# A change to a kernel

A Trainium2 kernel in Tile. Each change is traced through the code before it is run; then its result is given, and at the end why.

## The inputs

From the reference program:

~~~python
D_MODEL = 1024
BATCH = 1
SEQ = 256
DEPTH = 1
CHUNK = 64
PLE_DIM = 256
EPS = 1e-6
D_SGU = 1024
SGU_BLOCK = 128
SGU_HEADS = 8
SGU_HEAD_DIM = D_SGU // SGU_HEADS
D_CONV = 1024
CONV_WIDTH = 31
D_POOL = 1024
POOL_WINDOWS = (2, 4, 8, 16)
POOL_GROUPS = len(POOL_WINDOWS)
POOL_GROUP_DIM = D_POOL // POOL_GROUPS
N_BRANCH = 3
D_IN = 2 * D_SGU + 2 * D_CONV + D_POOL + N_BRANCH * D_MODEL
SPLITS = (2 * D_SGU, 2 * D_SGU + 2 * D_CONV, 2 * D_SGU + 2 * D_CONV + D_POOL)
D_FF = -(-8 * D_MODEL // (3 * 256)) * 256
DEPTH_2 = 2
N_MIXERS = 2
N_RET_LAYERS = (DEPTH_2 + 1) // 2
N_MLA_LAYERS = DEPTH_2 // 2
DN_ALPHA = (2.0 * DEPTH_2) ** 0.25
DN_BETA = (8.0 * DEPTH_2) ** -0.25
LN_EPS = 1e-5
ROPE_BASE = 10000.0
RET_HEADS = 4
RET_DK = D_MODEL // RET_HEADS
RET_DV = 2 * RET_DK
RET_HK = RET_HEADS * RET_DK
RET_HV = RET_HEADS * RET_DV
RET_IN = 2 * RET_HK + 2 * RET_HV
RET_CHUNK = 128
MLA_HEADS = 8
MLA_NOPE = 128
MLA_ROPE = 64
MLA_VDIM = 128
MLA_Q_RANK = 384
def setup_inputs(seed=0):
    out = dict(first_inputs(seed))
    for name, value in second_inputs(seed + 1).items():
        if name != "x":
            out[name + "_2"] = value
    return out
def setup_inputs(seed=0):
    import zlib
    import numpy as np
    out = dict(_drawn_inputs(seed))
    spreads = {}
    factors = {'g_sgu_v': 3.093,
     'b_sgu_v': 7.964,
     'b_dw': 3.241,
     'b_conv_ln': 7.104,
     'ret_gn_g_2': 8.0,
     'ret_gn_b_2': 8.0,
     'mla_q_norm_2': 8.0,
     'mla_kv_norm_2': 8.0,
     'peer_u_2': 2.939}
    for name, (base, spread) in spreads.items():
        noise = np.random.default_rng([zlib.crc32(name.encode()), seed]).standard_normal(out[name].shape)
        drawn = base * np.exp(spread * noise) if base else spread * noise
        out[name] = __import__('jax').numpy.asarray(drawn.astype(out[name].dtype))
    for name, factor in factors.items():
        out[name] = (out[name] * factor).astype(out[name].dtype)
    return out
~~~

## The kernel

This version passes the check below. Parts that the changes do not touch are left out, as marked.

~~~python
import math
from contextlib import ExitStack
import numpy as np
import concourse.bass as bass
import concourse.tile as tile
from concourse import mybir
from concourse._compat import with_exitstack
F32 = mybir.dt.float32
F32R = mybir.dt.float32r
F16 = mybir.dt.float16
I32 = mybir.dt.int32
U32 = mybir.dt.uint32
# ... lines 13 to 15 left out
P = 128
T = 256
D = 1024
KD = D // P
# ... lines 20 to 25 left out
PLAN = [
# ... lines 27 to 32 left out
    ("m_in", 8, 704), ("m_uqr", 3, 512), ("m_uqn", 3, 1024), ("m_kn", 2, 1024),
# ... lines 34 to 57 left out
C1 = float(np.float32(6.28125))
C2 = float(np.float32(0.0019350051879882812))
C3 = float(np.float32(TWO_PI - C1 - C2))
# ... lines 61 to 63 left out
BUD = {"w_conv": 1.25, "w_pin": 1.5, "w_u": 1.5, "w_v": 1.5, "w_gate": 2.4, "w_sgo": 0.9, "w_pgr": 0.0, "w_po": 0.9}
# ... lines 65 to 76 left out
def fused_kernel(ctx: ExitStack, tc: tile.TileContext, a: dict, out: bass.AP):
# ... lines 78 to 116 left out
    def issue_hi(limit):
        while st["hi"] < min(limit, len(units)):
# ... lines 119 to 121 left out
            if (n, i) not in F4:
                hi = wst.tile([P, 1024], F32R, tag="whi", name=f"whi{j}", bufs=AHEAD + 1)
                nc.scalar.activation(out=hi[:, :c], in_=raws[j][:, :c], func=AF.Copy)
# ... lines 125 to 141 left out
    def pump(budget):
        if not bg:
            return
        st["credit"] = min(st["credit"] + budget, 2.0)
# ... lines 146 to 161 left out
                    next(g)
                except StopIteration:
                    gens.remove(g)
                    if g in bg:
                        bg.remove(g)
    def take(name, i):
        j = st["use"]
        assert units[j][:2] == (name, i), (units[j], name, i)
        issue_split(j + 1)
        st["use"] += 1
        return splits.pop(j)
    def weight(name, i, budget=0.0):
        issue_split(st["use"] + 1 + AHEAD)
        w = take(name, i)
        pump(budget)
        return w
    def run_ahead(n=AHEAD):
        issue_split(st["use"] + n)
    def bank(i):
        return ps_big.tile([P, 512], F32, tag=f"bank{i}", name=f"bank{i}")
    def mm3(ps, w, x, start, stop):
        nc.tensor.matmul(ps, w[0], x[0], start=start, stop=False, skip_group_check=True)
        nc.tensor.matmul(ps, w[0], x[1], start=False, stop=False, skip_group_check=True)
        nc.tensor.matmul(ps, w[1], x[0], start=False, stop=stop, skip_group_check=True)
    def steps(stages, n):
        for t in range(n + len(stages) - 1):
            for i, f in enumerate(stages):
                if 0 <= t - i < n:
                    f(t - i)
            yield
    def lin_fm(name, xhl, nk, nf, evac, k0=0, budget=0.0, head=0, produce=None, post=None, i0=0, f_base=0, x32=None):
        def x_of(k):
            return xhl[:, 0, k0 + k, :], xhl[:, 1, k0 + k, :]
        if head:
            ws = [take(name, i0 + i) for i in range(head)]
            pss = [bank(i)[:, :T] for i in range(head)]
            stages = produce if isinstance(produce, list) else [produce] if produce else []
            pipe = steps(stages, nk)
            for _ in range(len(stages) + 1 if stages else 0):
                next(pipe)
            for k in range(nk):
                next(pipe, None)
                s = slice(k * P, (k + 1) * P)
                for i in range(head):
                    if len(ws[i]) == 1:
                        nc.tensor.matmul(pss[i], ws[i][0][:, s], x32[:, k0 + k, :], start=(k == 0), stop=(k == nk - 1), skip_group_check=True)
                    else:
                        mm3(pss[i], (ws[i][0][:, s], ws[i][1][:, s]), x_of(k), k == 0, k == nk - 1)
                if post:
                    post(k)
                if k == HS.get(name, nk - 1):
                    run_ahead(1)
            if post:
                post(None)
        w = None
        for f in range(head, nf):
            ps = ps_mm.tile([P, 512], F32, tag="mm", name="lps")
            for k in range(nk):
                t = f * nk + k
                if t % 8 == 0:
                    w = weight(name, i0 + t // 8, budget)
                s = slice((t % 8) * P, (t % 8 + 1) * P)
                if len(w) == 1:
                    nc.tensor.matmul(ps[:, :T], w[0][:, s], x32[:, k0 + k, :], start=(k == 0), stop=(k == nk - 1), skip_group_check=True)
                else:
                    mm3(ps[:, :T], (w[0][:, s], w[1][:, s]), x_of(k), k == 0, k == nk - 1)
                if t % 8 == 7:
                    issue_hi(st["use"] + 1 + AHEAD)
            if head and f == head:
                if post:
                    post(-1)
                for i in range(head):
                    evac(f_base + i, pss[i])
            evac(f_base + f, ps[:, :T])
    def tm_half(w, ps, o, xh, xl, ncol, first, last):
        n = min(512, ncol - o)
        nc.tensor.matmul(ps[:, :n], xh, w[0][:, o:o + n], start=first, stop=False, skip_group_check=True)
        nc.tensor.matmul(ps[:, :n], xh, w[1][:, o:o + n], start=False, stop=False, skip_group_check=True)
        nc.tensor.matmul(ps[:, :n], xl, w[0][:, o:o + n], start=False, stop=last, skip_group_check=True)
    def keep_warm(n):
# ... lines 242 to 248 stand in the diff
            w = take(name, i0 + k) if k < lead else weight(name, i0 + k, budget)
            if each:
                each(k)
            if mid and k == nk - 2:
                mid(psb)
            if after and k == nk - 1:
                table_ready()
# ... lines 256 to 262 stand in the diff
            keep_warm(warm)
        return psb
    def of_fm(xhl, k0=0):
        return lambda k, b: (xhl[:, 0, k0 + k, b * P:(b + 1) * P], xhl[:, 1, k0 + k, b * P:(b + 1) * P])
    def split_to(hi, lo, y):
        nc.scalar.activation(out=hi, in_=y, func=AF.Copy)
        nc.vector.tensor_tensor(out=lo, in0=y, in1=hi.bitcast(F32), op=ALU.subtract)
    def small(tag, n, dt=F32):
        return sm.tile([P, 8], dt, tag=tag, name=tag)[:, :n]
    def rstd_of(x, n):
        y, t = small("ry", n), small("rt", n)
        nc.vector.tensor_scalar(out=y.bitcast(I32), in0=x.bitcast(I32), scalar1=-0.5, scalar2=0x5F3759DF, op0=ALU.mult, op1=ALU.add)
        for _ in range(3):
            nc.vector.scalar_tensor_tensor(out=t, in0=y, scalar=-0.5, in1=y, op0=ALU.mult, op1=ALU.mult)
            nc.vector.tensor_tensor(out=t, in0=t, in1=x, op=ALU.mult)
            nc.vector.scalar_tensor_tensor(out=y, in0=t, scalar=1.5, in1=y, op0=ALU.add, op1=ALU.mult)
        return y
    nc.vector.memset(eps_t[:, 0:1], EPS1)
    nc.vector.memset(eps_t[:, 1:2], EPS2)
    def table_ready(func=AF.Sqrt):
        nc.scalar.activation(out=small("rt", 1), in_=eps_t[:, 0:1], func=func)
    def rstd_root(v, scale, eps, ahead=False):
        s, x = small("nm", 2), small("rx", 2)
        i = 0 if eps == EPS1 else 1
        nc.scalar.activation(out=s, in_=v, func=AF.Sqrt, scale=scale, bias=eps_t[:, i:i + 1])
        nc.vector.tensor_scalar(out=x, in0=v, scalar1=scale, scalar2=eps, op0=ALU.mult, op1=ALU.add)
        if ahead and GH:
            issue_hi(st["use"] + 3)
        return recip_root(s, x, 2)
    def recip_root(s, x, n):
        y, t = small("ry", n), small("rt", n)
        nc.vector.reciprocal(out=y, in_=s)
        nc.vector.scalar_tensor_tensor(out=t, in0=y, scalar=-0.5, in1=y, op0=ALU.mult, op1=ALU.mult)
        nc.vector.tensor_tensor(out=t, in0=t, in1=x, op=ALU.mult)
        nc.vector.scalar_tensor_tensor(out=y, in0=t, scalar=1.5, in1=y, op0=ALU.add, op1=ALU.mult)
        return y
    def ln_coeffs(rows, eps, root=False, ahead=False):
        return coeffs_of(ln_stats(rows), eps, root, ahead)
    def ln_stats(rows):
        bs = sm.tile([P, 2, 2, 6], F32, tag="bs", name="bs")
        mv = sm.tile([P, 2, 2], F32, tag="mv", name="mv")
        for b in range(2):
            for i, c in enumerate(rows[b]):
                nc.vector.bn_stats(out=bs[:, b, i, :], in_=c)
        for b in range(2):
            nc.vector.bn_aggr(out=mv[:, b, :], in_=bs[:, b, :len(rows[b]), :])
        return mv
    def coeffs_of(mv, eps, root=False, ahead=False):
        x, nm = small("rx", 2), small("nm", 2)
        if root:
            r = rstd_root(mv[:, :, 1], 1.0, eps, ahead)
        else:
            nc.vector.tensor_scalar(out=x, in0=mv[:, :, 1], scalar1=eps, scalar2=None, op0=ALU.add)
            r = rstd_of(x, 2)
        nc.vector.scalar_tensor_tensor(out=nm, in0=mv[:, :, 0], scalar=-1.0, in1=r, op0=ALU.mult, op1=ALU.mult)
        return r, nm
    def rms_coeff(rows, n, eps, junk):
        ss, x = sm.tile([P, 2, 2], F32, tag="ss", name="ss"), small("rx2", 2)
        for b in range(2):
            for i, c in enumerate(rows[b]):
                nc.scalar.activation(out=junk[:, :c.shape[-1]], in_=c, func=AF.Square, accum_out=ss[:, i, b:b + 1])
        if len(rows[0]) == 2:
            nc.vector.tensor_tensor(out=x, in0=ss[:, 0, :], in1=ss[:, 1, :], op=ALU.add)
        else:
            x = ss[:, 0, :]
        return rstd_root(x, 1.0 / n, eps, ahead=True)
    def transposes(src, k, ps):
        for b in range(2):
            nc.tensor.transpose(ps[:, b * P:(b + 1) * P], src[:, b, k * P:(k + 1) * P], ident)
    def ax():
        return ps_ax.tile([P, 512], F32, tag="ax", name="ax")
    def diags(r, pool):
        dgs = []
        for b in range(2):
            dg = pool.tile([P, P], F32, tag="dg", name="dg", bufs=2)
            nc.vector.tensor_scalar(out=dg, in0=ident, scalar1=r[:, b:b + 1], scalar2=None, op0=ALU.mult)
            dgs.append(dg)
        return dgs
    def spread(dgs, dst):
        ps = ax()
        for b in range(2):
            nc.tensor.matmul(ps[:, b * P:(b + 1) * P], ones, dgs[b], start=True, stop=True, skip_group_check=True)
        nc.vector.tensor_copy(out=dst, in_=ps[:, :T])
    def add_alpha_h(psb, h):
        for k in range(KD):
            for b in range(2):
                nc.tensor.matmul(psb[b][k // 4][:, (k % 4) * P:(k % 4 + 1) * P], h[:, k, b * P:(b + 1) * P], C("alphai"),
                                 start=False, stop=False, skip_group_check=True)
# ... lines 351 to 356 left out
    class LnTail:
        def __init__(self, y, g, b_, h, hl):
            self.y, self.g, self.b_, self.h, self.hl = y, g, b_, h, hl
        def after(self, psb):
            r, nm = ln_coeffs(psb, EPS2, root=True, ahead=True)
            for h in range(2):
                s_ = slice(512 * h, 512 * h + 512)
                nc.vector.tensor_scalar(out=self.y[:, 1, s_], in0=psb[1][h], scalar1=r[:, 1:2], scalar2=nm[:, 1:2], op0=ALU.mult, op1=ALU.add)
                nc.scalar.activation(out=self.y[:, 0, s_], in_=psb[0][h], func=AF.Identity, scale=r[:, 0:1], bias=nm[:, 0:1])
# ... lines 366 to 369 left out
        def split(self, k):
            if k in HA:
                nc.scalar.activation(out=self.hl[:, 0, k, :], in_=self.h[:, k, :], func=AF.Copy)
# ... lines 373 to 375 left out
    def sincos(ang, sn, cs, pool, n, c1=0.9, c2=1.2):
# ... lines 377 to 384 left out
        nc.vector.tensor_scalar(out=ang, in0=ang, scalar1=float(np.float32(3.1415925)), scalar2=float(np.float32(-3.1415925)), op0=ALU.min, op1=ALU.max)
# ... lines 386 to 416 left out
    def sq_mm(sq, k, ssp):
        for b in range(2):
            nc.tensor.matmul(ssp[:, b:b + 1], sq[:, b * P:(b + 1) * P], ones[:, 0:1], start=(k == 0 and b == 0), stop=(k == KD - 1),
                             skip_group_check=True)
# ... lines 421 to 433 left out
    for k in range(2):
        for b in range(2):
            nc.tensor.matmul(ssp[:, b:b + 1], gates[:, k, b * P:(b + 1) * P], ones[:, 0:1], start=(k == 0 and b == 0), stop=(k == 1),
                             skip_group_check=True)
# ... lines 438 to 443 left out
    def pr_x(k):
        nc.vector.scalar_tensor_tensor(out=hn32[:, k, :], in0=xT[:, k, :], scalar=V("g_mix_pre", k), in1=bA, op0=ALU.mult, op1=ALU.mult)
        nc.scalar.activation(out=hl[:, 0, k, :], in_=hn32[:, k, :], func=AF.Copy)
# ... lines 447 to 454 left out
    def tmp(pool, name):
        return pool.tile([P, T], F32, tag="sig", name=name, bufs=2)
    def ev_conv(f, ps):
        c = f // 2
        if f % 2 == 0:
            s = tmp(mx, "sig")
# ... lines 461 to 479 left out
    def conv_stats():
        bs = sm.tile([P, 32], F32, tag="cbs", name="cbs", bufs=1)[:, 0:24].rearrange("p (b g s) -> p b g s", b=2, g=2)
        for g in range(2):
# ... lines 483 to 486 left out
            for b in range(2):
# ... lines 488 to 492 left out
                nc.scalar.activation(out=acct[:, g, b, :], in_=ps, func=AF.Copy)
# ... lines 494 to 505 left out
    lin_fm("w_conv", hl, KD, 16, ev_conv, head=2, produce=[pr_x, pr_x2], budget=BUD["w_conv"], x32=hn32)
# ... lines 507 to 516 left out
    psb = lin_tm("w_pin", of_fm(hl), KD, budget=BUD["w_pin"])
    for b in range(2):
        for o in (0, 512):
            nc.scalar.activation(out=pin[:, b, o:o + 512], in_=psb[b][o // 512], func=AF.Copy)
# ... lines 521 to 523 left out
    lin_fm("w_u", hl, KD, 8, ev_u, budget=BUD["w_u"])
    psb = lin_tm("w_v", of_fm(hl), KD, budget=BUD["w_v"])
    v = mx.tile([P, 2, 1024], F32, tag="v", name="v")
    for b in range(2):
        for o in (0, 512):
            nc.scalar.activation(out=v[:, b, o:o + 512], in_=psb[b][o // 512], func=AF.Gelu_apprx_tanh)
    hl2 = mx.tile([P, 2, KD, T], F32R, tag="hl2", name="hl2")
    def sgu():
# ... lines 532 to 547 left out
        for h in range(8):
            ps = bank(2 + h % 2)
            for b in range(2):
                nc.tensor.matmul(ps[:, b * P:(b + 1) * P], v[:, b, h * P:(h + 1) * P], wsT[:, h, :], start=True, stop=True, skip_group_check=True)
            yield None
            t = tmp(mx, "sgt")
# ... lines 554 to 562 left out
    lin_fm("w_gate", hl, KD, 24, ev_gate, budget=BUD["w_gate"], x32=hn32)
    drain_bg(g_sgu)
    def mk_branch(gi, first, last=None):
        def ev(f, ps):
# ... lines 567 to 572 left out
            t = tmp(mx, "brt")
# ... lines 574 to 582 left out
    def ev_sgo(f, ps):
        br_s(f, ps)
        p2 = ax()
        s_ = slice(f * P, (f + 1) * P)
        nc.tensor.matmul(p2[:, 0:T], pin[:, 0, s_], band[:, f // 2, 0:T], start=True, stop=False, skip_group_check=True)
        nc.tensor.matmul(p2[:, P:T], pin[:, 1, s_], band[:, f // 2, T:T + P], start=False, stop=True, skip_group_check=True)
        nc.scalar.activation(out=hl3[:, 0, f, :], in_=p2[:, :T], func=AF.Copy)
        nc.vector.tensor_tensor(out=hl3[:, 1, f, :], in0=p2[:, :T], in1=hl3[:, 0, f, :].bitcast(F32), op=ALU.subtract)
    lin_fm("w_sgo", hl2, KD, 8, ev_sgo, budget=BUD["w_sgo"])
    hl4 = mx.tile([P, 2, KD, T], F32R, tag="hl2", name="hl4")
    def ev_pgr(c, ps):
        nc.scalar.activation(out=hl4[:, 0, c, :], in_=ps, func=AF.Copy, scale=V("s_pool", c))
        nc.vector.scalar_tensor_tensor(out=hl4[:, 1, c, :], in0=ps, scalar=V("s_pool", c), in1=hl4[:, 0, c, :].bitcast(F32),
                                       op0=ALU.mult, op1=ALU.subtract)
    for gi in range(4):
        for f in range(2):
            c = 2 * gi + f
            gp = bank(c % 4)[:, :T]
            for k in range(2):
# ... lines 602 to 604 left out
                s = slice((t % 8) * P, (t % 8 + 1) * P)
# ... lines 606 to 609 left out
    lin_fm("w_po", hl4, KD, 8, mk_branch(2, False), budget=BUD["w_po"])
# ... lines 611 to 614 left out
        ps = ax()
# ... lines 616 to 623 left out
    class RmsTail:
        def __init__(self, y, junk, g, h_in, h_out):
            self.y, self.junk, self.g, self.h_in, self.h_out = y, junk, g, h_in, h_out
        def after(self, psb):
            r = rms_coeff(psb, D, EPS1, self.junk)
            for h in range(2):
                s_ = slice(512 * h, 512 * h + 512)
                nc.vector.tensor_scalar(out=self.y[:, 1, s_], in0=psb[1][h], scalar1=r[:, 1:2], scalar2=None, op0=ALU.mult)
                nc.scalar.activation(out=self.y[:, 0, s_], in_=psb[0][h], func=AF.Copy, scale=r[:, 0:1])
# ... lines 633 to 641 left out
    lin_tm("w_out", of_fm(hl5), KD, after=rt1.after, warm=WRM)
# ... lines 643 to 645 left out
    def pr_ffn(k):
        nc.scalar.activation(out=hl[:, 0, k, :], in_=h1[:, k, :], func=AF.Copy, scale=V("g_ffn_pre", k))
# ... lines 648 to 665 left out
    def ev_ff(f, ps):
# ... lines 667 to 680 left out
        else:
            nc.vector.tensor_tensor(out=t, in0=t, in1=held["s"], op=ALU.mult)
            nc.scalar.activation(out=fhl[:, 0, j, :], in_=t, func=AF.Copy)
# ... lines 684 to 690 left out
    def tables():
# ... lines 692 to 701 left out
        yield from sincos(ang, sn, cs, ff, T)
# ... lines 703 to 716 left out
        for hd in range(5):
# ... lines 718 to 740 left out
    lin_tm("w_fo", of_fm(fhl), NFF, after=rt2.after, budget=1.2)
# ... lines 742 to 744 left out
    def ev_ple(i):
        nc.scalar.activation(out=pple[:, 2 * i:2 * i + 2, :].rearrange("p a t -> p (a t)"), in_=pps[i], func=AF.Copy)
    for f in range(8):
        for k in range(2):
# ... lines 749 to 754 left out
            s = slice((t % 8) * P, (t % 8 + 1) * P)
# ... lines 756 to 783 left out
    def ev_qk(f, ps):
        t = rt.tile([P, T], F32, tag="qkx", name="qkx", bufs=4)
        nc.scalar.activation(out=t, in_=ps, func=AF.Copy, scale=1.0 if f < 8 else 1.0 / 16.0)
# ... lines 787 to 838 left out
    for hf in range(2):
        psb = lin_tm("r_v", of_fm(hl), KD, i0=8 * hf, each=rv_each if hf else None)
        for b in range(2):
            for o in (0, 512):
                dst = vr[:, b, hf * 1024 + o:hf * 1024 + o + 512]
                if o == 0:
                    nc.scalar.activation(out=dst, in_=psb[b][o // 512], func=AF.Copy)
                else:
                    nc.vector.tensor_copy(out=dst, in_=psb[b][o // 512])
        if hf == 0:
            for hd in range(4):
                ps = ax()
                for mb in range(2):
                    for k in range(2):
                        nc.tensor.matmul(ps[:, mb * T:(mb + 1) * T], kr[:, 2 * hd + k, mb * P:(mb + 1) * P], qr[:, 2 * hd + k, :],
                                         start=(k == 0), stop=(k == 1), skip_group_check=True)
# ... lines 855 to 857 left out
        for hd, y0, at in RSCH:
# ... lines 859 to 861 left out
        for hd, y0, at in RSCH:
# ... lines 863 to 870 left out
    lin_tm("r_o", of_fm(yhl), 16, mid=lambda psb: add_alpha_h(psb, hre), after=lt.after, warm=WRM)
    NCAND = 80
    NEG = -3.0e38
    def peer(layer, hl, lt, hm, scope, after_of, mid_of=None, beside_v=()):
# ... lines 875 to 879 left out
        def open_x():
# ... lines 881 to 893 left out
            def scratch(shape, dt=F32):
                n = int(np.prod(shape))
# ... lines 896 to 903 left out
        def ev_q(f, ps):
# ... lines 905 to 909 left out
            nc.scalar.activation(out=q, in_=ps, func=AF.Copy)
# ... lines 911 to 917 left out
        def score(f):
            q = box.pop(("q", f))
            p2 = ax()
            for b in range(2):
                nc.tensor.matmul(p2[:, b * P:(b + 1) * P], q[:, b * P:(b + 1) * P], box["keys"][:, f, :], start=True, stop=True, skip_group_check=True)
            nc.scalar.activation(out=box["sc"][:, :, f, :], in_=p2[:, :T].rearrange("p (b k) -> p b k", b=2), func=AF.Copy)
            done["s"] = f + 1
        def topk():
# ... lines 926 to 953 left out
            for b in range(2):
# ... lines 955 to 964 left out
                for h0 in range(0, 8, 2):
# ... lines 966 to 973 left out
                    if h0 in (0, 4):
                        c = h0 // 4
                        nc.scalar.activation(out=big[2 * c], in_=tiv[:, :, c, :].unsqueeze(3).to_broadcast(B16), func=AF.Copy)
# ... lines 977 to 1017 left out
                bs = slice(b * P, (b + 1) * P)
                for i, dst in enumerate((i1h, i2h)):
                    nc.scalar.activation(out=dst[:, bs, :], in_=twice(ps[:, i * P:(i + 1) * P]), func=AF.Copy)
# ... lines 1021 to 1024 left out
            nc.vector.tensor_reduce(out=sm, in_=gt, axis=AX.X, op=ALU.add)
# ... lines 1026 to 1035 left out
            nc.scalar.activation(out=gh, in_=twice(ps[:, :T]), func=AF.Copy)
            nc.vector.tensor_tensor(out=gl, in0=twice(ps[:, :T]), in1=gh, op=ALU.subtract)
            yield 0.8
        lin_fm(f"p_q{layer}", hl, KD, 16, ev_q, head=2, produce=[lt.rows, lt.split], budget=1.2)
# ... lines 1040 to 1044 left out
        def g_onehot():
# ... lines 1046 to 1048 left out
            ts_ = slice(4 * n, 4 * n + 4)
# ... lines 1050 to 1061 left out
        def g_mm():
# ... lines 1063 to 1065 left out
            for j in range(4):
                s = slice(j * P, (j + 1) * P)
                nc.tensor.matmul(ps[:, s], oh_[:, j, :], o1[:, j, :], start=True, stop=False, skip_group_check=True)
                nc.tensor.matmul(ps[:, s], ol[:, j, :], o1[:, j, :], start=False, stop=True, skip_group_check=True)
            gps[n] = ps
            gst["mm"] += 1
        def g_evac():
            n = gst["ev"]
            ps = gps.pop(n).rearrange("p (t i) -> p i t", t=4)
            ts_ = slice(4 * n, 4 * n + 4)
# ... lines 1076 to 1078 left out
            if d < P:
                nc.scalar.activation(out=X[:, d:, ts_], in_=ps[:, d:, :], func=AF.Copy, scale=SC)
# ... lines 1081 to 1101 left out
        for e in range(P):
            w = take(f"p_u{layer}", e)
            ps = bank(e % 4) if e < P - 4 else ps_mm.tile([P, 512], F32, tag="mm", name="ups")
            for k in range(KD):
                s = slice(k * P, (k + 1) * P)
                mm3(ps[:, :T], (w[0][:, s], w[1][:, s]), (hl[:, 0, k, :], hl[:, 1, k, :]), k == 0, k == KD - 1)
            if e < 3:
                score(13 + e)
            more = 0
            if gst["mm"] < gst["oh"]:
                g_mm()
                more = 1
            if e == 92:
                drain_bg()
            prev[e] = ps
            def beside():
                if bg:
                    pump(1.3)
                    gst["e0"] = e + 1
                elif gst["oh"] < min(NG, NG * (1.0 - max(0.0, (P - 4 - e) / (P - 4 - gst["e0"])) ** 1.15)):
                    g_onehot()
            if e > 0:
                finish(e - 1, more, beside)
            else:
                beside()
            run_ahead(2)
        finish(P - 1, 0)
        while gst["ev"] < NG:
            if gst["ev"] < gst["mm"]:
                g_evac()
            if gst["mm"] < gst["oh"]:
                g_mm()
            if gst["oh"] < NG:
                g_onehot()
        h_ = keep.tile([P, KD, T], F32, tag="hl", name="hre")
        nc.gpsimd.dma_start(out=h_, in_=box["hsp"])
        cs_ = {}
        def prep(e):
            if e >= P or e in cs_:
                return
            ch = pp.tile([P, T], F32R, tag="o1", name="ch", bufs=2)
            cl = pp.tile([P, T], F32R, tag="ohh", name="cl", bufs=2)
            split_to(ch, cl, X[:, e, :])
            cs_[e] = (ch, cl)
        prep(0)
        last = {}
        def each(k):
            if k == 64 and mid_of:
                mid_of(X)
            prep(k + 1)
        def x_of(k, b):
            ch, cl = cs_[k]
            return ch[:, b * P:(b + 1) * P], cl[:, b * P:(b + 1) * P]
        def mid(psb):
            add_alpha_h(psb, h_)
            last["after"] = after_of(X)
        bg.extend(beside_v)
        lin_tm(f"p_v{layer}", x_of, P, each=each, mid=mid, budget=0.6, after=lambda psb: last["after"](psb), warm=0 if layer else WRM)
        return box["PE"], X
    hl2_box = {}
    def after0(X):
        flat = X.rearrange("p a b -> p (a b)")
        y = flat[:, 0:2048].rearrange("p (b f) -> p b f", b=2)
        hm_ = X[:, 8:16, :]
        hl_ = new_hl()
        hl2_box["lt"] = LnTail(y, "lf_g0", "lf_b0", hm_, hl_)
        hl2_box["hl"], hl2_box["hm"] = hl_, hm_
        return hl2_box["lt"].after
    sc2 = keep.tile([P, 144], F32, name="sc2")[:, 0:128].rearrange("p (a b o f) -> p a b o f", a=2, b=2, o=1)
    sn2, cs2 = sc2[:, 0], sc2[:, 1]
    def angles():
        nc.gpsimd.dma_start(out=posc, in_=a["posc"])
        posf = eps_t[:, 2:4]
        ang = keep.tile([P, 64], F32, name="angm")
        for _ in range(16):
            yield None
        nc.vector.tensor_copy(out=posf, in_=posc)
        for b in range(2):
            nc.vector.tensor_scalar(out=ang[:, b * 32:(b + 1) * 32], in0=C("invf64"), scalar1=posf[:, b:b + 1], scalar2=None, op0=ALU.mult)
        yield 2.5
        yield from sincos(ang, sn2.rearrange("p b o f -> p (b o f)"), cs2.rearrange("p b o f -> p (b o f)"), keep, 64, 2.5, 2.5)
    PE0, X = peer(0, hl, lt, hm, [RT, TB], after0, beside_v=[angles()])
    lt, hl, hm = hl2_box["lt"], hl2_box["hl"], hl2_box["hm"]
    pipe = steps([lt.rows, lt.split], KD)
    def x_of_m(k, b):
        if b == 0:
# ... lines 1188 to 1194 stand in the diff
    ml = ML.enter_context(tc.tile_pool(name="ml", bufs=1))
    hm = ml.tile([P, KD, T], F32, name="hm")
# ... lines 1197 to 1206 stand in the diff
        ps = ax()
        transposes(cqk, k, ps)
        g = V("q_norm", k) if k < 3 else V("kv_norm", k - 3)
        nc.scalar.activation(out=cqhl[:, 0, k, :], in_=ps[:, :T], func=AF.Copy, scale=g)
        nc.vector.scalar_tensor_tensor(out=cqhl[:, 1, k, :], in0=ps[:, :T], scalar=g, in1=cqhl[:, 0, k, :].bitcast(F32),
                                       op0=ALU.mult, op1=ALU.subtract)
    for k in range(3):
        cq_t(k)
    mjunk = ml.tile([P, 512], F32, name="mjunk")
    rqs = ml.tile([P, 16], F32, name="rqs")[:, 0:2]
    SCL = 192.0 ** -0.5
    ss, x4 = small("ss4", 4), small("x4", 4)
    def lat_norm(k):
        if k == 0:
            for b in range(2):
                nc.scalar.activation(out=mjunk[:, 0:256], in_=kvr[:, b, 0:256], func=AF.Square, accum_out=ss[:, b:b + 1])
            for b in range(2):
                nc.scalar.activation(out=mjunk[:, 0:384], in_=cqk[:, b, 0:384], func=AF.Square, accum_out=ss[:, 2 + b:3 + b])
        if k == LK:
            for o, n in ((0, 256), (2, 384)):
                nc.vector.tensor_scalar(out=x4[:, o:o + 2], in0=ss[:, o:o + 2], scalar1=1.0 / n, scalar2=EPS2, op0=ALU.mult, op1=ALU.add)
            nc.scalar.activation(out=ss, in_=x4, func=AF.Sqrt)
            r = recip_root(ss, x4, 4)
            for b in range(2):
                nc.vector.tensor_scalar(out=cqk[:, b, 384:640], in0=kvr[:, b, 0:256], scalar1=r[:, b:b + 1], scalar2=None, op0=ALU.mult)
# ... lines 1232 to 1240 stand in the diff
    def rope_tm(src, dst, c, s, tmp, cost):
        x1, x2 = src[:, :, 0:32], src[:, :, 32:64]
        for (p1, p2, o, op) in ((c, s, 0, ALU.subtract), (s, c, 32, ALU.add)):
            t = tmp()
            nc.vector.tensor_tensor(out=dst[:, :, o:o + 32], in0=x1, in1=p1, op=ALU.mult)
            nc.vector.tensor_tensor(out=t, in0=x2, in1=p2, op=ALU.mult)
            nc.vector.tensor_tensor(out=dst[:, :, o:o + 32], in0=dst[:, :, o:o + 32], in1=t, op=op)
            yield cost
# ... lines 1249 to 1263 stand in the diff
            nc.scalar.activation(out=qrT[:, k, :], in_=ps[:, :T], func=AF.Copy)
            if k % 2:
                yield 1.0
    def ev_q(f, ps):
        if f in (F3, F3 + 1):
            cq_t(3 if f == F3 else 4)
        nc.scalar.activation(out=qnT[:, f, :], in_=ps, func=AF.Copy)
    def ev_k(f, ps):
        nc.scalar.activation(out=knT[:, f, :], in_=ps, func=AF.Copy)
    bg.append(ropes())
    lin_fm("m_uqn", cqhl, 3, 8, ev_q, budget=MB[0])
    lin_fm("m_kn", cqhl, 2, 8, ev_k, k0=3, budget=MB[1])
    drain_bg()
    hre = ml.tile([P, KD, T], F32, name="hre")
    nc.gpsimd.dma_start(out=hre, in_=hsp)
    vm = ml.tile([P, 2, 1024], F32, name="vm")
    ohl = ml.tile([P, 2, 8, T], F32R, name="ohl")
# ... lines 1281 to 1293 stand in the diff
        for b in range(2):
            nc.scalar.activation(out=pr[:, b, :], in_=ps[:, b * T:(b + 1) * T], func=AF.Exp, scale=rqs[:, b:b + 1], bias=mxv[:, b:b + 1],
                                 accum_out=sv[:, b:b + 1])
        nc.vector.reciprocal(out=sv, in_=sv)
        for b in range(2):
            nc.vector.tensor_scalar(out=pr[:, b, :], in0=pr[:, b, :], scalar1=sv[:, b:b + 1], scalar2=None, op0=ALU.mult)
        pr_t[hd] = pr
    def att_trans(hd):
        pr = pr_t.pop(hd)
        pt = ml.tile([P, 2, T], F32, tag="pt", name="pt", bufs=2)
        ps = ax()
        for kb in range(2):
            for b in range(2):
                nc.tensor.transpose(ps[:, kb * T + b * P:kb * T + (b + 1) * P], pr[:, b, kb * P:(kb + 1) * P], ident)
        nc.vector.tensor_copy(out=pt.rearrange("p a b -> p (a b)"), in_=ps)
        pt_t[hd] = pt
    def att_out(hd):
        pt = pt_t.pop(hd)
        ps = ax()
        for kb in range(2):
            nc.tensor.matmul(ps[:, :T], vm[:, kb, hd * P:(hd + 1) * P], pt[:, kb, :], start=(kb == 0), stop=(kb == 1))
        nc.scalar.activation(out=ohl[:, 0, hd, :], in_=ps[:, :T], func=AF.Copy)
        nc.vector.tensor_tensor(out=ohl[:, 1, hd, :], in0=ps[:, :T], in1=ohl[:, 0, hd, :].bitcast(F32), op=ALU.subtract)
    att_scores(0)
    psb = lin_tm("m_v", of_fm(cqhl, 3), 2, each=lambda k: k and att_scores(1))
    for b in range(2):
        for o in (0, 512):
            if o:
                nc.scalar.activation(out=vm[:, b, o:o + 512], in_=psb[b][o // 512], func=AF.Copy)
            else:
                nc.vector.tensor_copy(out=vm[:, b, o:o + 512], in_=psb[b][o // 512])
    att_trans(0)
    att_scores(2)
    att_trans(1)
    att_out(0)
    def att_each(k):
        if k + 3 < 8:
            att_scores(k + 3)
        if k + 2 < 8:
            att_trans(k + 2)
        if k + 1 < 8:
            att_out(k + 1)
    yl = ml.tile([P, 2, 1024], F32, name="yl")
    hl = new_hl()
    lt = LnTail(yl, "lm_g1", "lm_b1", hm, hl)
    lin_tm("m_o", of_fm(ohl), 8, each=att_each, mid=lambda psb: add_alpha_h(psb, hre), after=lt.after, warm=WRM)
    def gb_of(X):
        return X.rearrange("p a b -> p (a b)")[:, 2048:4096].rearrange("p (b f) -> p b f", b=2)
    def mid1(X):
        nc.gpsimd.dma_start(out=gb_of(X), in_=a["gb_last"])
    def after1(X):
        flat = X.rearrange("p a b -> p (a b)")
        y = flat[:, 0:2048].rearrange("p (b f) -> p b f", b=2)
        gb = gb_of(X)
        def after(psb):
            r, nm = ln_coeffs(psb, EPS2, root=True, ahead=True)
            for h in range(2):
                for b in range(2):
                    s = slice(512 * h, 512 * h + 512)
                    nc.scalar.activation(out=y[:, b, s], in_=psb[b][h], func=AF.Identity, scale=r[:, b:b + 1], bias=nm[:, b:b + 1])
                    nc.vector.tensor_tensor(out=y[:, b, s], in0=y[:, b, s], in1=gb[:, 0, s], op=ALU.mult)
                    nc.vector.tensor_tensor(out=y[:, b, s], in0=y[:, b, s], in1=gb[:, 1, s], op=ALU.add)
                    nc.sync.dma_start(out=out[b * P:(b + 1) * P, s], in_=y[:, b, s])
        return after
    PE1, X = peer(1, hl, lt, hm, [ML], after1, mid1)
    PE1.close()
def _fm_tiles(w):
    K, F = w.shape
    t = w.reshape(K // P, P, F // P, P).transpose(2, 0, 1, 3).reshape(-1, P, P)
    return t.reshape(-1, 8, P, P).transpose(0, 2, 1, 3).reshape(-1, P, 1024)
def _cols(v):
    return np.asarray(v).reshape(-1, P).T
def _constants():
    f = np.float32
    c = {}
    c["ident"] = np.eye(P, dtype=f)
    c["ones"] = np.ones((P, P), f)
    c["alphai"] = (np.eye(P) * ALPHA).astype(f)
    inv = f(10000.0) ** (-np.arange(0, 256, 2, dtype=f) / f(256))
    c["invf"] = inv.astype(f).reshape(P, 1)
    t = np.arange(T)
    band = [((t[None] >= t[:, None]) & (t[None] < t[:, None] + w)) / np.minimum(t + 1, w).astype(f) - np.eye(T) for w in WINDOWS]
    c["band"] = np.stack([np.concatenate([b[:P], b[P:, P:]], axis=1) for b in band], 1).astype(f)
    m = np.arange(T).reshape(2, P).T[:, :, None]
    n = np.arange(T)[None, None, :]
    c["rf"] = np.maximum(n - m, 0).astype(f).reshape(P, -1)
    c["rb"] = np.maximum(m - n, 0).astype(f).reshape(P, -1)
    inv = f(10000.0) ** (-np.arange(0, 64, 2, dtype=f) / f(64))
    c["invf64"] = np.tile(inv.astype(f), (P, 1))
    return {"cst": np.concatenate([c[n_] for n_, _ in CSTS], axis=1).astype(f), "band": c["band"],
            "rfb": np.concatenate([c["rf"], c["rb"]], axis=1)}
def _layout(i):
    i = {k: np.asarray(v) for k, v in i.items()}
    a = {}
    a["xT"] = i["x"].reshape(T, KD, P).transpose(2, 1, 0)
    a["pT"] = i["p"].reshape(T, 2, P).transpose(2, 1, 0)
    w = i["w_in"][0]
    u, v = w[:, 0:1024], w[:, 1024:2048]
    ca, cg = _fm_tiles(w[:, 2048:3072]), _fm_tiles(w[:, 3072:4096])
    a["w_conv"] = np.stack([cg, ca], 1).reshape(16, P, 1024)
    a["w_gate"] = _fm_tiles(w[:, 5120:8192])
    a["w_u"] = _fm_tiles(u)
    a["w_v"] = v.reshape(8, P, 1024)
    a["w_pin"] = w[:, 4096:5120].reshape(8, P, 1024)
    a["w_sgo"] = _fm_tiles(i["w_sgu_out"][0])
    a["w_pgr"] = i["w_pool"][0].reshape(4, 2, P, 2, P).transpose(0, 3, 1, 2, 4).reshape(2, 8, P, P).transpose(0, 2, 1, 3).reshape(2, P, 1024)
    a["w_po"] = _fm_tiles(i["w_pool_out"][0])
    a["w_co"] = _fm_tiles(i["w_conv_out"][0])
    a["w_ple"] = _fm_tiles(i["w_ple"][0])
    a["w_out"] = i["w_out"][0].reshape(8, P, 1024)
    fi = i["w_ffn_in"][0]
    fg, fu = _fm_tiles(fi[:, :NFF * P]), _fm_tiles(fi[:, NFF * P:])
    a["w_fi"] = np.stack([fg, fu], 1).reshape(2 * NFF, P, 1024)
    a["w_fo"] = i["w_ffn_out"][0].reshape(NFF, P, 1024)
    a["w_pleg"] = _fm_tiles(i["w_ple_gate"][0])
    rw = i["ret_w_in_2"][0]
    a["r_qk"] = _fm_tiles(rw[:, :2048])
    a["r_v"] = rw[:, 2048:4096].reshape(8, P, 2, 1024).transpose(2, 0, 1, 3).reshape(16, P, 1024)
    a["r_g"] = _fm_tiles(rw[:, 4096:])
    a["r_o"] = i["ret_w_out_2"][0].reshape(16, P, 1024)
    for l in range(2):
        a[f"p_q{l}"] = _fm_tiles(i["peer_w_q_2"][l])
# ... lines 1416 to 1422 stand in the diff
    kv = i["mla_w_ukv_2"][0].reshape(256, 8, 256)
    a["m_kn"] = _fm_tiles(kv[:, :, :128].reshape(256, 1024))
    a["m_v"] = kv[:, :, 128:].reshape(2, P, 1024)
    a["m_o"] = i["mla_w_out_2"][0].reshape(8, P, 1024)
    a["w_sT"] = i["w_sgu_s"][0].transpose(2, 0, 1)
    a["b_s"] = np.broadcast_to(i["b_sgu_s"][0][None], (P, 8, P))
    a["gb_last"] = np.broadcast_to(np.stack([i["ln_ffn_g_2"][1], i["ln_ffn_b_2"][1]])[None], (P, 2, 1024))
    pos = i["positions_2"].reshape(T)
    a["pos"] = np.broadcast_to(pos[None], (P, T))
    a["posc"] = pos.reshape(2, P).T
    v = {
        "g_mix_pre": _cols(i["g_mix_pre"][0]),
        "w_dw": i["w_dw"][0, :, 0].reshape(CONV_W, KD, P).transpose(2, 1, 0).reshape(P, -1),
        "b_dw": _cols(i["b_dw"][0]), "g_conv": _cols(i["g_conv_ln"][0]), "b_conv": _cols(i["b_conv_ln"][0]),
        "s_pool": _cols(i["s_pool"][0]), "g_ffn_pre": _cols(i["g_ffn_pre"][0]),
        "gn_g": _cols(i["ret_gn_g_2"][0]), "gn_b": _cols(i["ret_gn_b_2"][0]),
        "q_norm": _cols(i["mla_q_norm_2"][0]), "kv_norm": _cols(i["mla_kv_norm_2"][0]),
        "lm_g0": _cols(i["ln_mix_g_2"][0]), "lm_b0": _cols(i["ln_mix_b_2"][0]),
        "lf_g0": _cols(i["ln_ffn_g_2"][0]), "lf_b0": _cols(i["ln_ffn_b_2"][0]),
        "lm_g1": _cols(i["ln_mix_g_2"][1]), "lm_b1": _cols(i["ln_mix_b_2"][1]),
        "lgd": np.broadcast_to(i["ret_log1m_decay_2"][0].reshape(1, 8), (P, 8)),
        "g_mix_post": _cols(i["g_mix_post"][0]), "g_ffn_post": _cols(i["g_ffn_post"][0]),
        "g_sv": _cols(i["g_sgu_v"][0]), "b_sv": _cols(i["b_sgu_v"][0]),
    }
    a["vec"] = np.concatenate([v[n] for n, _ in VECS], axis=1)
    a.update(_constants())
    a["io"] = np.tile(np.concatenate([np.arange(P, dtype=np.float16), np.repeat(np.arange(16, dtype=np.float16), 16)]), (P, 1))
    return {k: np.ascontiguousarray(x) for k, x in a.items()}
def kernel(**inputs):
    import concourse.bacc as _bacc
    import concourse.tile as _tile
    from concourse import mybir as _mybir
    from concourse.bass_utils import run_bass_kernel_spmd as _run
    nc = _bacc.Bacc("TRN2", target_bir_lowering=False, num_devices=1)
    arrays, aps = {}, {}
    for name, arr in _layout(inputs).items():
        arrays[f"in_{name}_dram"] = arr
        aps[name] = nc.dram_tensor(f"in_{name}_dram", arr.shape, _mybir.dt.from_np(arr.dtype), kind="ExternalInput").ap()
    o = nc.dram_tensor("out_0_dram", (T, D), F32, kind="ExternalOutput").ap()
    with _tile.TileContext(nc) as tc:
        fused_kernel(tc, aps, o)
    r = _run(nc, [arrays], core_ids=[0])
    return r.results[0]["out_0_dram"].reshape(1, T, D)
~~~

## The check

Each version is built for the chip and then run in the instruction-level simulator with its race detector on. The run must end, and the outputs must be finite and agree with the reference within bounds. A version can fail by a data race, a semaphore race, a deadlock, NaN or inf, wrong values, a read of memory that it has not written, or a refusal by the build. The simulator fills memory that was never written with NaN and refuses most reads of bytes that still belong to an earlier tile. Tile gives a tile its slot at its first write; tiles of one tag take their slots in the order in which the code first writes them, while other ready work may be reordered; a deadlock over slots is found when the kernel is built.

## Change 1, to the kernel above

~~~diff
--- before.py
+++ after.py
@@ -242,7 +242,7 @@
         ps = ax()
         for _ in range(n):
             nc.tensor.matmul(ps[:, 0:384], idle[:, 0:P], idle, start=True, stop=True, skip_group_check=True)
-    def lin_tm(name, x_of, nk, ncol=1024, i0=0, budget=0.0, mid=None, after=None, psb=None, each=None, lead=0, warm=0):
+    def lin_tm(name, x_of, nk, ncol=1024, i0=0, budget=0.0, mid=None, after=None, psb=None, each=None, lead=0, warm=0, half=512):
         if psb is None:
             psb = [[bank(0), bank(1)], [bank(2), bank(3)]]
         for k in range(nk):
@@ -256,7 +256,7 @@
             for b in range(2):
                 xs = x_of(k, b)
                 for h, ps in enumerate(psb[b]):
-                    tm_half(w, ps, 512 * h, *xs, ncol, k == 0, k == nk - 1)
+                    tm_half(w, ps, half * h, *xs, ncol if h else min(half, ncol), k == 0, k == nk - 1)
         if after:
             after(psb)
         if warm:
@@ -1188,7 +1188,7 @@
             for _ in range(1 if k else 4):
                 next(pipe, None)
         return of_fm(hl)(k, b)
-    psb = lin_tm("m_in", x_of_m, KD, ncol=704, lead=2)
+    psb = lin_tm("m_in", x_of_m, KD, ncol=704, lead=2, half=320)
     hsp = spill(hm)
     PE0.close()
     ML = ExitStack()
@@ -1197,10 +1197,9 @@
     cqk = ml.tile([P, 2, 640], F32, name="cqk")
     kvr = ml.tile([P, 2, 320], F32, name="kvr")
     for b in range(2):
-        nc.vector.tensor_copy(out=cqk[:, b, 0:384], in_=psb[b][0][:, 0:384])
+        nc.vector.tensor_copy(out=cqk[:, b, 0:384], in_=psb[b][1][:, 0:384])
     for b in range(2):
-        nc.scalar.activation(out=kvr[:, b, 0:128], in_=psb[b][0][:, 384:512], func=AF.Copy)
-        nc.scalar.activation(out=kvr[:, b, 128:320], in_=psb[b][1][:, 0:192], func=AF.Copy)
+        nc.scalar.activation(out=kvr[:, b, :], in_=psb[b][0][:, 0:320], func=AF.Copy)
     ml.tile([P, 112], F32, name="gap3")
     cqhl = ml.tile([P, 2, 5, T], F32R, name="cqhl")
     def cq_t(k):
@@ -1232,9 +1231,10 @@
             nc.vector.tensor_scalar(out=rqs, in0=r[:, 2:4], scalar1=SCL, scalar2=None, op0=ALU.mult)
     psq = [bank(0), bank(1)]
     lin_tm("m_uqr", of_fm(cqhl), 3, ncol=512, psb=[[x] for x in psq], each=lat_norm)
-    kro = ml.tile([P, 2, 2, 64], F32, name="kro")
+    kro = ml.tile([P, 2, 2, 2, 64], F32, name="kro")
+    nc.gpsimd.memset(kro, 0.0)
     qro = ml.tile([P, 2, 8, 64], F32, name="qro")
-    krT = ml.tile([P, T], F32, name="krT")
+    krT = ml.tile([P, 2, T], F32, name="krT")
     qrT = ml.tile([P, 4, T], F32, name="qrT")
     qnT = ml.tile([P, 8, T], F32, name="qnT")
     knT = ml.tile([P, 8, T], F32, name="knT")
@@ -1249,15 +1249,16 @@
     def ropes():
         def tmp(n):
             return lambda: ml.tile([P, 8, 32], F32, tag="ropet", name="ropet", bufs=2)[:, :n, :]
-        yield from rope_tm(kvr[:, :, 256:320], kro[:, :, 0, :], cs2[:, :, 0, :], sn2[:, :, 0, :], tmp(2), 0.4)
-        nc.vector.tensor_copy(out=kro[:, :, 1, :], in_=kro[:, :, 0, :])
+        yield from rope_tm(kvr[:, :, 256:320], kro[:, :, 0, 0, :], cs2[:, :, 0, :], sn2[:, :, 0, :], tmp(2), 0.4)
+        nc.vector.tensor_copy(out=kro[:, :, 1, 1, :], in_=kro[:, :, 0, 0, :])
         for b in range(2):
             c, s = (x[:, b, :, :].to_broadcast([P, 8, 32]) for x in (cs2, sn2))
             yield from rope_tm(psq[b].rearrange("p (h f) -> p h f", h=8), qro[:, b], c, s, tmp(8), 1.0)
         yield None
         ps = ax()
-        transposes(kro.rearrange("p b c f -> p b (c f)"), 0, ps)
-        nc.scalar.activation(out=krT, in_=ps[:, :T], func=AF.Copy)
+        for c in range(2):
+            transposes(kro.rearrange("p b c h f -> p b (c h f)"), c, ps[:, c * T:(c + 1) * T])
+        nc.scalar.activation(out=krT.rearrange("p c t -> p (c t)"), in_=ps, func=AF.Copy)
         for k in range(4):
             ps = ax()
             transposes(qro.rearrange("p b h f -> p b (h f)"), k, ps)
@@ -1281,13 +1282,12 @@
     pr_t, pt_t = {}, {}
     def att_scores(hd):
         pr = ml.tile([P, 2, T], F32, tag="pr", name="pr", bufs=2)
-        rs = slice(64 * (hd % 2), 64 * (hd % 2) + 64)
         ps = ps_mm.tile([P, 512], F32, tag="mm", name="aps")
         for b in range(2):
             o = ps[:, b * T:(b + 1) * T]
             qs = slice(b * P, (b + 1) * P)
             nc.tensor.matmul(o, qnT[:, hd, qs], knT[:, hd, :], start=True, stop=False, skip_group_check=True)
-            nc.tensor.matmul(o, qrT[rs, hd // 2, qs], krT[rs, :], start=False, stop=True, skip_group_check=True)
+            nc.tensor.matmul(o, qrT[:, hd // 2, qs], krT[:, hd % 2, :], start=False, stop=True, skip_group_check=True)
         mxv, sv = small("mxv", 2), small("sv", 2)
         nc.vector.tensor_reduce(out=mxv, in_=ps.rearrange("p (b k) -> p b k", b=2), axis=AX.X, op=ALU.max)
         nc.vector.scalar_tensor_tensor(out=mxv, in0=mxv, scalar=-1.0, in1=rqs, op0=ALU.mult, op1=ALU.mult)
@@ -1416,7 +1416,7 @@
         a[f"keys{l}"] = i["peer_sub_keys_2"][l].reshape(16, P, P).transpose(2, 0, 1)
         a[f"p_u{l}"] = i["peer_u_2"][l].reshape(P, P, KD, P).transpose(0, 3, 2, 1).reshape(P, P, 1024)
         a[f"p_v{l}"] = i["peer_v_2"][l].reshape(P, P, 1024)
-    a["m_in"] = i["mla_w_in_2"][0].reshape(8, P, 704)
+    a["m_in"] = np.roll(i["mla_w_in_2"][0], 320, axis=1).reshape(8, P, 704)
     uq = i["mla_w_uq_2"][0].reshape(384, 8, 192)
     a["m_uqr"] = uq[:, :, 128:].reshape(3, P, 512)
     a["m_uqn"] = _fm_tiles(uq[:, :, :128].reshape(384, 1024))
~~~

### Trace

1. The diff, hunk by hunk.
- `lin_tm` gains `half=512`. The `tm_half` call takes offset `half * h` and a column limit `ncol if h else min(half, ncol)`. PSUM tags are bank0 to bank3.
- The `m_in` call passes `half=320`.
- The copies out of PSUM change: `cqk` reads `psb[b][1][:, 0:384]`, and `kvr` reads `psb[b][0][:, 0:320]` in one activation per b.
- `kro` grows to `[P, 2, 2, 2, 64]` with a GpSimd memset, and `krT` grows to `[P, 2, T]`.
- `ropes` writes `kro[:, :, 0, 0, :]`, copies it to `kro[:, :, 1, 1, :]`, does four transposes into one `ax` bank, and evacuates 512 columns.
- `att_scores` drops `rs` and contracts over 128 partitions with `krT[:, hd % 2, :]`.
- The host layout rolls `m_in` by 320 columns.

2. The default path of `lin_tm`. For ncol=1024, half=512: h=0 has o=0 and limit min(512,1024)=512, so n=512. At h=1, o=512, limit 1024, n=512. Both match the old sizes. For `m_uqr`, ncol=512 and only h=0 exists: limit 512, n=512. The positional order is `w, ps, o, xh, xl, ncol, first, last`, and `*xs` supplies two values, so the call lines up. No other caller changes.

3. `m_in` with half=320. At h=0: o=0, limit min(320,704)=320, n=320, weight columns 0:320 into `ps[:, :320]`. At h=1: o=320, limit 704, n=min(512,384)=384, weight columns 320:704 into `ps[:, :384]`. The last weight column read is 703, inside the 704 of the PLAN entry. Each output fits one 2 KiB bank (1280 and 1536 bytes). For k=0 the first matmul has start=True in each of the four banks; for k=3 all have start=False; at k=7 the third matmul has stop=True. Each bank holds one group, so no start clears the bits of another, which is the hazard that the Trainium skill's PSUM page describes.

4. Does the roll go the right way? `np.roll(w, 320, axis=1)` gives new[j] = old[(j-320) mod 704]. new[0] = old[384], new[319] = old[703], new[320] = old[0], new[703] = old[383]. The old code took columns 0:384 as q latent and 384:704 as kv plus rope (128 from bank half 0, 192 from half 1). So half 0 now carries old 384:704 and half 1 carries old 0:384. The array is (1024, 704) after `[0]`, since the old reshape to (8, 128, 704) held; axis 1 is the columns and the reshape still splits the rows.

5. The evacuations. `cqk[:, b, 0:384]` reads the 384 columns that h=1 wrote. `kvr[:, b, :]` is 320 wide and reads the 320 that h=0 wrote. Bytes past 320 or 384 of those banks are not read. Later, `kvr[:, b, 0:256]` is the kv latent and `kvr[:, :, 256:320]` the rope part, as before. `psq = [bank(0), bank(1)]` takes the slots of `psb[0][0]` and `psb[0][1]`; their readers are the `kvr` and `cqk` copies for b=0, written earlier in the code. Those readers wait on nothing from `m_uqr`, so the slots can be released without a cycle.

6. `kro` contents. Who writes each 64-wide block? The memset covers all 2*2*2*64 = 512 floats per partition. It is traced before `ropes()` is even created, so the overlap with the VectorE writes is a tracked write after write. `rope_tm` writes (c=0, h=0), o=0:32 and 32:64, for both b. The copy writes (c=1, h=1). Blocks (0,1) and (1,0) stay zero. The GpSimd target is SBUF, which is legal; the pattern is one contiguous run of four free dimensions, and the skill's SBUF page gives a 4-D operand layout.

7. Shapes in the rope. dst `kro[:, :, 0, 0, :]` is [P, 2, 64], and its slices are [P, 2, 32], matching `src` halves, `cs2[:, :, 0, :]` and `tmp(2)`. The copy takes [P, 2, 64] to [P, 2, 64]. The query ropes are untouched.

8. Transposes. `"p b c h f -> p b (c h f)"` gives [P, 2, 256]. With k=c the slice is c*128:(c+1)*128, exactly the (h f) block of that c. The destination is `ps[:, c*T:(c+1)*T]` then `[:, b*P:(b+1)*P]`: columns 0:128, 128:256, 256:384, 384:512. All fill one 2 KiB bank with no overlap. Nothing accumulates, so the bits cleared between transposes do not matter. The activation reads 512 columns, all written, into `krT` viewed as [P, 512], column c*256 + b*128 + token. That is `krT[:, c, token]`.

9. Does the full contraction give the old score? For hd=0: `qrT[:, 0, qs]` has head 0 on partitions 0:64 and head 1 on 64:128; `krT[:, 0, :]` has k on 0:64 and zeros on 64:128. The head 1 products are finite times zero. For hd=3: `qrT[:, 1, :]` has head 3 on 64:128, and `krT[:, 1, :]` has k on 64:128, zeros below. For hd=7: `qrT[:, 3, :]`, c=1, likewise. `qrT` is written on all 128 partitions by the k loop of `ropes`, so no NaN meets a zero. `drain_bg()` stands before `att_scores(0)`, so both tensors are traced before their readers.

10. Matmul legality: stationary is [128, 128] fp32, moving is [128, 256] fp32, output is 256 columns of the `mm` bank, the same as the `qnT` matmul beside it. For b=1, start=True clears bits of the whole bank after group b=0 has finished; the data stays. The former switch to 64-row tiles is gone, so every matmul of the group now spans all the row groups.

11. Space: `kro` goes from 1024 to 2048 bytes and `krT` from 1024 to 2048, 2 KiB more per partition. The listed `ml` tiles come to about 106 KiB. The pool opens after `PE0.close()`, whose X alone was 128*256*4 = 128 KiB. What stays open beside `ml` in the second `peer` is in left-out lines, so the total cannot be formed. Nothing printed suggests that it is at the limit.

12. Reuse of the memory freed by PE0: the memset may become ready early on GpSimd. It writes `kro`, whose bytes may have belonged to X or its scratch. Slot release depends on all accessors of the old tiles, and the Tile-made semaphores cover a GpSimd writer as any other. It reads nothing, so it waits for no data.

13. Weighing: the riskiest new access is the full 128-partition read of `krT` and `kro`, where an unwritten block would bring stale data or a refused read. `nc.gpsimd.memset(kro, 0.0)` closes it. The column swap is closed by `np.roll(..., 320, axis=1)` agreeing with `half=320`. Left over is the 2 KiB of growth against an unseen total. The forecast is that the version passes.

Verdict before the run: it passes the check (chance of passing: 91 in 100).

### Result

The version passed the check. It also gave the right result on a Trainium2 chip.

## Why change 1 passed

A near version read memory that it had not written, or went out of bounds:

~~~text
RuntimeError: Attempt to read data for psum tensor bank1_17560 (id: 519) accessed memory that's potentially conflicting with
  - bank1_14656 (line 181, id: 514)
~~~

From that version to this one:

~~~diff
--- before.py
+++ after.py
@@ -257,5 +257,5 @@
                 xs = x_of(k, b)
                 for h, ps in enumerate(psb[b]):
-                    tm_half(w, ps, half * h, *xs, min(ncol, half * (h + 1)), k == 0, k == nk - 1)
+                    tm_half(w, ps, half * h, *xs, ncol if h else min(half, ncol), k == 0, k == nk - 1)
         if after:
             after(psb)
~~~

The easiest place to break was the second half of `m_in`. The halves are uneven: 320 columns, then 704 - 320 = 384. `tm_half` computes `n = min(512, ncol - o)`, so the limit passed for h=1 must be 704. The line `ncol if h else min(half, ncol)` passes 704, giving n = 384, the width that `cqk` reads with `psb[b][1][:, 0:384]`.

The near version passed `min(ncol, half * (h + 1))`, which is min(704, 640) = 640, so n = 320. Columns 320 to 383 of `psb[b][1]` were read without a write from this tile. The message fits: a read of `bank1_17560` meets bytes of the earlier `bank1_14656`, and `bank1` is the tag of `psb[0][1]`. That those are exactly the 64 columns is likely, since the message names no columns. The defaults hide the slip: with half=512 and ncol=1024, both expressions give 512 columns per half.

The deciding rule, that most reads of an earlier tile's bytes are refused, comes from the stated check and the message. The weight order holds too: rolling by 320 puts old columns 384 to 703 first and 0 to 383 after them. The near version on a chip: not run.

The trace in hindsight. The forecast was right. Step 3 decided it by computing both halves with `tm_half`: "o=320, limit 704, n=min(512,384)=384". Step 5 matched the written widths to the two evacuations, and step 4 matched the roll to the swap.

Step 11's growth recounts to 2048 bytes, and its listed `ml` tiles to 108544 bytes, or 106 KiB. Its total rested on left-out lines; the passing build settles that space doubt, and also the slot-cycle question of step 5. Step 12 relied on Tile's ordering of the freed bytes, and the race detector found nothing there. The chip run gave the right result.

To carry over. When a matmul output is split into uneven halves, compute the written width of each half from the limit actually passed, and compare it with the columns that each evacuation reads. Defaults that divide evenly can hide a wrong limit.
